# A change to a kernel

A Trainium2 kernel in raw Bass. Each change is traced through the code before it is run; then its result is given, and at the end why.

## The inputs

From the reference program:

~~~python
D_MODEL = 1024
BATCH = 1
SEQ = 1024
DEPTH = 1
N_META = 16
EPS = 1e-6
ATT_HEADS = 8
Q_LORA = 384
KV_LORA = 256
QK_NOPE = 128
QK_ROPE = 64
V_HEAD = 128
ROPE_THETA = 10000.0
ATT_WIDTH = ATT_HEADS * V_HEAD
Q_BLOCK = 128
SSM_HEADS = 16
SSM_HEAD_DIM = 64
SSM_WIDTH = SSM_HEADS * SSM_HEAD_DIM
SSM_GROUPS = 2
SSM_HEADS_PER_GROUP = SSM_HEADS // SSM_GROUPS
SSM_STATE = 128
CONV_K = 4
CHUNK = 128
CONV_DIM = SSM_WIDTH + 2 * SSM_GROUPS * SSM_STATE
MIX_WIDTH = ATT_WIDTH + SSM_WIDTH
D_FF = 4 * D_MODEL
IN_SPLITS = (Q_LORA, KV_LORA, QK_ROPE, SSM_WIDTH, CONV_DIM, SSM_HEADS)
IN_WIDTH = sum(IN_SPLITS)
IN_OFFSETS = tuple(int(v) for v in np.cumsum(IN_SPLITS)[:-1])
kernel_name = "hymba_mla_ssd_sandwich_layer"
_drawn_inputs = setup_inputs
def setup_inputs(seed: int = 0) -> dict:
    key = jax.random.key(seed)
    ks = jax.random.split(key, 24)
    f32 = jnp.float32
    def nrm(k, shape, fan_in):
        return jax.random.normal(k, shape, f32) * (fan_in ** -0.5)
    def gain(k, shape):
        return 1.0 + 0.05 * jax.random.normal(k, shape, f32)
    dt0 = jnp.exp(jax.random.uniform(ks[10], (DEPTH, SSM_HEADS), f32) * (jnp.log(0.1) - jnp.log(0.001)) + jnp.log(0.001))
    return {
        "x": jax.random.normal(ks[0], (BATCH, SEQ, D_MODEL), f32),
        "meta_tokens": jax.random.normal(ks[1], (N_META, D_MODEL), f32),
        "norm_mix_pre": gain(ks[2], (DEPTH, D_MODEL)),
        "w_in": nrm(ks[3], (DEPTH, D_MODEL, IN_WIDTH), D_MODEL),
        "q_a_norm": gain(ks[4], (DEPTH, Q_LORA)),
        "w_q_up": nrm(ks[5], (DEPTH, Q_LORA, ATT_HEADS * (QK_NOPE + QK_ROPE)), Q_LORA),
        "kv_a_norm": gain(ks[6], (DEPTH, KV_LORA)),
        "w_kv_up": nrm(ks[7], (DEPTH, KV_LORA, ATT_HEADS * (QK_NOPE + V_HEAD)), KV_LORA),
        "conv_w": nrm(ks[8], (DEPTH, CONV_K, CONV_DIM), CONV_K),
        "conv_b": 0.01 * jax.random.normal(ks[9], (DEPTH, CONV_DIM), f32),
        "dt_bias": dt0 + jnp.log(-jnp.expm1(-dt0)),
        "a_log": jnp.log(jax.random.uniform(ks[11], (DEPTH, SSM_HEADS), f32, 1.0, 16.0)),
        "d_skip": gain(ks[12], (DEPTH, SSM_HEADS)),
        "ssm_norm": gain(ks[13], (DEPTH, SSM_WIDTH)),
        "w_out": nrm(ks[14], (DEPTH, MIX_WIDTH, D_MODEL), MIX_WIDTH),
        "norm_mix_post": gain(ks[15], (DEPTH, D_MODEL)),
        "norm_mlp_pre": gain(ks[16], (DEPTH, D_MODEL)),
        "w_mlp_up": nrm(ks[17], (DEPTH, D_MODEL, D_FF), D_MODEL),
        "w_mlp_down": nrm(ks[18], (DEPTH, D_FF, D_MODEL), D_FF),
        "norm_mlp_post": gain(ks[19], (DEPTH, D_MODEL)),
    }
def setup_inputs(seed=0):
    import zlib
    import numpy as np
    out = dict(_drawn_inputs(seed))
    spreads = {}
    factors = {'q_a_norm': 8.0, 'kv_a_norm': 8.0, 'conv_b': 39.329, 'd_skip': 8.0, 'ssm_norm': 8.0}
    for name, (base, spread) in spreads.items():
        noise = np.random.default_rng([zlib.crc32(name.encode()), seed]).standard_normal(out[name].shape)
        drawn = base * np.exp(spread * noise) if base else spread * noise
        out[name] = __import__('jax').numpy.asarray(drawn.astype(out[name].dtype))
    for name, factor in factors.items():
        out[name] = (out[name] * factor).astype(out[name].dtype)
    return out
~~~

## The kernel

This version passes the check below. Parts that the changes do not touch are left out, as marked.

~~~python
import numpy as np
import concourse.bass as bass
from concourse import mybir
F32 = mybir.dt.float32
F32R = mybir.dt.float32r
BF16 = mybir.dt.bfloat16
ALU = mybir.AluOpType
ACT = mybir.ActivationFunctionType
AX = mybir.AxisListType
P = 128
D = 1024
SEQ = 1024
# ... lines 13 to 15 left out
NT = SEQ // P
QL, KVL, ROPE, NOPE, VH = 384, 256, 64, 128, 128
HEADS = 8
SSMW, GROUPS, STATE, SH, SHD = 1024, 2, 128, 16, 64
CONVW = SSMW + 2 * GROUPS * STATE
DFF = 4096
# ... lines 22 to 26 left out
RING = 16
# ... lines 28 to 31 left out
        self.nc, self.of = nc, {}
# ... lines 33 to 38 left out
        self.of = {n: s for n, s in self.of.items() if n in keep}
# ... lines 40 to 52 left out
PARAM = {}
_at = 0
for _n, _w in (("pre", KD), ("mlp", KD), ("qa", QL // P), ("kva", KVL // P), ("convw", 4 * CONVW // P), ("convb", CONVW // P)):
    PARAM[_n] = _at
    _at += _w
NPARAM = _at
O_RING = 6144
# ... lines 60 to 63 left out
O_DCOL = O_DT - 64
# ... lines 65 to 67 left out
F_KEPT = ("A11", "A12", "A22", "S1", "S2", "S3", "S4")
# ... lines 69 to 73 left out
    k.nc, k.io, k.sem, m = nc, io, Sems(nc), Map(nc)
# ... lines 75 to 77 left out
    k.par, o = m.at("par", [P, NPARAM], F32, o)
# ... lines 79 to 123 left out
def cut_block(pool, k, fam, n, width, turn=0, by_stages=0, at=None):
    pool.wait_ge(k.sem(f"{fam}_landed{n % STAGES}"), 16 * (n // STAGES + 1) + by_stages)
    src = k.stage[:, n % STAGES, 0:width]
    slot = n % RING if at is None else at
    hi, lo = k.whi[:, slot, 0:width], k.wlo[:, slot, 0:width]
# ... lines 129 to 131 left out
def cut_hi(act, k, fam, n, at=None):
    act.wait_ge(k.sem(f"{fam}_landed{n % STAGES}"), 16 * (n // STAGES + 1))
    slot = n % RING if at is None else at
    act.activation(k.whi[:, slot, :], k.stage[:, n % STAGES, :], ACT.Copy).then_inc(k.sem(fam + "_hi"), 1)
def cut_lo(dve, k, fam, n, at=None):
    slot = n % RING if at is None else at
# ... lines 138 to 149 left out
    for n, (src, dst, name) in enumerate(((k.wq_f, k.wq, "a_q_in"), (k.wk_f, k.wk, "a_k_in"))):
# ... lines 151 to 153 left out
        a, hi, lo = (x[:, :, :].rearrange("p a b -> p (a b)") for x in (src, *dst))
# ... lines 155 to 159 left out
    a, hi, lo = (x[:, :, :, :].rearrange("p a u b -> p (a u b)") for x in (k.wv_f, *k.wv))
# ... lines 161 to 164 left out
def phase_norm(k):
    nc, sem, m, ps, io = k.nc, k.sem, k.map, k.ps, k.io
# ... lines 167 to 176 left out
    junk, _ = m.at("x_junk", [P, D], F32, o)
# ... lines 178 to 183 left out
    own_cols, _ = m.at("cols", [P, 2 * KD], F32, O_DCOL)
    k.dcol, k.wcol = own_cols[:, 0:KD], own_cols[:, KD:2 * KD]
    k.rrow, _ = m.at("r_row", [P, POS], F32, O_RROW)
# ... lines 187 to 283 left out
        for n, (bank, c0, w) in enumerate(RR):
# ... lines 285 to 288 left out
    def on_vector(dve):
        def stats():
            own = sem("rs1")
# ... lines 292 to 393 left out
        for bank, c0, w in RR:
# ... lines 395 to 408 left out
def rsqrt_after(dve, k, r, v, s, t, name, count, own, base=0):
# ... lines 410 to 445 left out
HEAD_USE = """
# ... lines 447 to 453 left out
def phase_project(k):
    nc, sem, m, ps, io, hT = k.nc, k.sem, k.map, k.ps, k.io, k.hT
# ... lines 456 to 465 left out
    xdT, _ = m.at("xdT", [P, 2, SEQ], F32, o - 8 * SEQ)
# ... lines 467 to 554 left out
            eng.wait_ge(sem("z_done"), NT * (c - 4))
# ... lines 556 to 597 left out
                sp.wait_ge(sem("xt2_out"), q + 1)
# ... lines 599 to 662 left out
                    pe.wait_ge(sem("xt2_out"), f)
# ... lines 664 to 747 left out
                mm.then_inc(sem("z_done"), 1)
                if g == 11:
                    dt_sums()
        pe.wait_ge(sem("xt2_out"), NXT)
        pe.wait_ge(sem("p_diff"), 2)
        pe.wait_ge(sem("z_done"), 2 * NT)
# ... lines 754 to 807 left out
    def on_scalar(act):
        def out_x(f, part):
            act.wait_ge(sem("x_turned"), 3 * f + part + 1)
            src = ps[:, 6, :].rearrange("p (a b) -> p a b", b=P) if part == 0 else ps[0:META, 6, 0:P]
            if f < KD:
                if part == 0 and f >= 2:
                    act.wait_ge(sem(f"xt_sent{f % 2}"), 32 * (f // 2))
                dst = xt[:, f % 2, 0:4, :] if part == 0 else xt[0:META, f % 2, NT, :]
                act.activation(dst, src, ACT.Copy).then_inc(sem(f"xt{part}_out"), 1)
            else:
                if f > KD:
                    act.wait_ge(sem("btm_sent" if part == 2 else "bt_sent"), 32 * (f - KD))
                dst = bt[0][:, 0:4, :] if part == 0 else bt[0][0:META, NT, :]
# ... lines 821 to 995 left out
            dve.tensor_scalar(cks[0:rows, t, :], ps[0:rows, t % 4, 0:KVL + ROPE], r_in[0:rows, t:t + 1], None, ALU.mult).then_inc(sem("ck_raw"), 1)
            dve.tensor_scalar(k.dt[0:rows, t, :], ps[0:rows, t % 4, KVL + ROPE:KVL + ROPE + SH], r_in[0:rows, t:t + 1], None, ALU.mult).then_inc(sem("ck_out"), 1)
        def scaled_z(g):
            dve.wait_ge(sem("z_done"), g + 1)
# ... lines 1000 to 1201 left out
    hi, lo = (x[:, q % 2, :, :].rearrange("p a b -> p (a b)") for x in k.wl)
    dve.tensor_tensor(lo, k.ps[:, bank, :], hi.bitcast(F32), ALU.subtract).then_inc(k.sem("s_wlo"), 1)
def phase_attend(k):
    nc, sem, m, ps, io = k.nc, k.sem, k.map, k.ps, k.io
# ... lines 1206 to 1227 left out
    both_at, _ = m.at("s_aT", [P, 2, 2, KD, P], F32R, o_prob - 2 * KD * P * 4)
# ... lines 1229 to 1252 left out
    def turn_bank(b, i, more=True):
# ... lines 1254 to 1259 left out
        c0, w = TC[c]
# ... lines 1261 to 1336 left out
        sp.wait_ge(sem("fresh"), 1)
# ... lines 1338 to 1376 left out
    def on_gpsimd(pool):
# ... lines 1378 to 1382 left out
        def weighted(p):
# ... lines 1384 to 1388 left out
            by = lambda x: x[:, t, 4 * j:4 * j + 4].unsqueeze(2).broadcast_to([P, 4, SHD])
# ... lines 1390 to 1416 left out
                pool.sem_clear(sem(FIRST_USE[-1])).then_inc(sem("fresh"), 1)
# ... lines 1418 to 1438 left out
        for e in range(2):
            if e:
                pool.wait_ge(sem("s_sel"), e)
            pool.tensor_tensor(k.sel[:, :, e, 64 * e:64 * e + 64], k.pick[:, :].bitcast(F32).unsqueeze(2).broadcast_to([P, 4, 64]),
                               k.zero[:, 0:4].unsqueeze(2).broadcast_to([P, 4, 64]), ALU.add).then_inc(sem("s_sel"), 1)
        pool.wait_ge(sem("p_xwhi"), 1)
        for g in range(GROUPS):
            own = slice(512 * g, 512 * g + 512)
            pool.tensor_tensor(k.xh0[1][0:META, own], xwm[:, own], k.xh0[0][0:META, own].bitcast(F32), ALU.subtract).then_inc(sem("p_xwlo"), 1)
        pool.wait_ge(sem("s_run_lo"), 1)
        for q in range(SH // 4):
            if q:
                pool.wait_ge(sem("s_run"), q)
            pool.tensor_tensor(k.run[0][:, 4 * q:4 * q + 4, :], k.turned[:, 0, :].bitcast(F32).unsqueeze(1).broadcast_to([P, 4, P]),
                               k.heads[:, 4 * q:4 * q + 4].unsqueeze(2).broadcast_to([P, 4, P]), ALU.mult).then_inc(sem("s_run"), 1)
# ... lines 1454 to 1459 left out
    def on_tensor(pe):
# ... lines 1461 to 1525 left out
        def turn(h, b, more=True):
# ... lines 1527 to 1617 left out
        pe.wait_ge(sem("fresh"), 1)
# ... lines 1619 to 1632 left out
    def on_scalar(act):
        def high(h, b, more=True):
            for i, (_, p0, np_) in of_block(b):
                act.wait_ge(sem("a_t"), NB * h + i + 1)
                act.activation(pT[0][:, p0:p0 + np_, P * (b % 4):P * (b % 4) + P],
                               ps[:, turn_bank(b, i, more), 0:P * np_].rearrange("p (a b) -> p a b", b=P), ACT.Copy).then_inc(sem("a_t_hi"), 1)
# ... lines 1639 to 1647 left out
        def piece(h, u, n, bank=None):
            act.wait_ge(sem("a_proj"), PIECES * h + n + 1)
            for src, dst in evacs(n, u, piece_bank(n) if bank is None else bank):
                act.activation(dst[0], src, ACT.Copy).then_inc(sem("a_e_hi"), 1)
        def values(i, n):
            act.wait_ge(sem("a_vproj"), VPIECES * i + n + 1)
            src, dst = evac_v(n)
            act.activation(dst[0], src, ACT.Copy).then_inc(sem("a_v_hi"), 1)
# ... lines 1656 to 1708 left out
        act.wait_ge(sem("fresh"), 1)
# ... lines 1710 to 1719 left out
    def on_vector(dve):
# ... lines 1721 to 1735 left out
        def low(h, b, more=True):
# ... lines 1737 to 1744 left out
        def piece(h, u, n, bank=None):
            e = evacs(n, u, piece_bank(n) if bank is None else bank)
            dve.wait_ge(sem("a_e_hi"), NE * h + n + 1)
            for src, dst in e:
                dve.tensor_tensor(dst[1], src, dst[0].bitcast(F32), ALU.subtract).then_inc(sem("a_e_lo"), 1)
        def values(i, n):
            dve.wait_ge(sem("a_v_hi"), VPIECES * i + n + 1)
            src, dst = evac_v(n)
            dve.tensor_tensor(dst[1], src, dst[0].bitcast(F32), ALU.subtract).then_inc(sem("a_v_lo"), 1)
# ... lines 1754 to 1824 left out
        dve.wait_ge(sem("fresh"), 1)
# ... lines 1826 to 1839 left out
GRP = 512
SUB = 256
FIRST_SUB, SUBS = GRP // SUB, DFF // SUB
FT = GRP // P
HALF = RING // 2
LAST = NT - 1
UP = 2 * FT
STEPS = 14
SLOTS = 8
def phase_rest(k):
    nc, sem, m, ps, io = k.nc, k.sem, k.map, k.ps, k.io
# ... lines 1851 to 1855 left out
    o_f1 = o
    o_acc = o_f1 + 8 * SEQ * 4
    slot = lambda n: O_RING + 4096 * n
    def plain(name, shape, o):
        return m.at(name, shape, F32, o)[0]
# ... lines 1861 to 1863 left out
    QA, QB, QC, QD = (plain("t_" + n, Q4, slot(4 + 2 * i)) for i, n in enumerate("abcd"))
    T1 = [x[:, 0:4, 512:1024] for x in HM]
    T2 = split("t2", Q4, slot(0), slot(2))
# ... lines 1867 to 1883 stand in the diff
    W_RAW = [plain(f"dw{i}_raw", [P, 512], x + 2048) for i, x in enumerate(O_W)]
# ... lines 1885 to 1894 stand in the diff
    def w_source(n):
        return room4[:, n % STAGES, :] if n >= FAR else k.stage[:, n % STAGES, :]
# ... lines 1897 to 1904 left out
    assert o <= o_f1
    o_gT = o_f1
# ... lines 1907 to 1909 left out
    assert o == o_acc
    eb, o = m.at("eb", [P, SSMW], F32, o + 320)
    mixs, o = m.at("mixs", [P, D], F32, o)
# ... lines 1913 to 1917 left out
    mix, o = m.at("m_mix", [P, 2, D], F32, o_xw)
    assert o <= o_acc
    wrow, _ = m.at("m_wrow", [P, D], F32, k.o_relu)
    junk, o = m.at("m_junk", [P, D], F32, o_gT)
# ... lines 1922 to 1929 left out
    h, o = m.at("m_h", [P, 2, D], F32, o_acc + 320)
    hn, o = m.at("m_hn", [P, 2, D], F32, o)
# ... lines 1932 to 1943 left out
    nth_mix = {x: i for i, x in enumerate(MIXES)}
    mix_half = {(t, c): 1 - c if (t, c) in ((LAST, 0), (LAST - 1, 1)) else c for t, c in MIXES}
    nth_half = {x: sum(mix_half[y] == mix_half[x] for y in MIXES[:i]) for i, x in enumerate(MIXES)}
    UNITS = [(0, 0), (1, 0), (0, 1), (1, 1)] + [(t, c) for t in range(2, NT - 2) for c in range(2)] + [(NT - 2, 0), (NT - 1, 0), (NT - 2, 1), (NT - 1, 1)]
    unit = {u: i for i, u in enumerate(UNITS)}
    FIRST_MM = {(0, 0): (0, 1), (1, 0): (6, 7), (0, 1): (5, 2), (1, 1): (4, 3)}
    def unit_banks(i):
        return FIRST_MM[UNITS[i]] if i < 4 else ((6, 7), (0, 1))[i % 2]
    FUSED = (0, 1, NT - 2, NT - 1)
# ... lines 1953 to 1955 left out
    stat = {x: i for i, x in enumerate(STATS)}
    up = io["w_mlp_up"][0].rearrange("(k p) (g n) -> g k p n", p=P, n=GRP)
    down = io["w_mlp_down"][0].rearrange("(g j p) (c n) -> g j c p n", p=P, j=FT, n=512)
    up_q = io["w_mlp_up"][0].rearrange("(i k p) (g e n) -> g e i p k n", i=2, p=P, e=2, n=P)
# ... lines 1960 to 1967 left out
    PRODUCTS = ("A11", "S1", "S2", "S4", "S3", "A12", "A22")
    MOVING = {"A11": B11, "S1": T1, "S2": T2, "S4": B22, "S3": T3, "A12": B21, "A22": T4}
# ... lines 1970 to 1978 stand in the diff
        return ps[:, 4 * (i % 2) + which, :]
    DOWN = (("A11", "B11"), ("A12", "B21"), ("S2", "T2"), ("S1", "T1"), ("S3", "T3"), ("S4", "B22"), ("A22", "T4"))
# ... lines 1981 to 1983 left out
    def nth_sum(q):
        return PAIRS * SUMMED.index(q // PAIRS) + q % PAIRS + 1
# ... lines 1986 to 1991 left out
    def on_sync(sp):
# ... lines 1993 to 2030 left out
        def store_h(t):
            sp.wait_ge(sem("m_h"), t + 1)
            sp.dma_start(rows(io["out"][0], t), h[:, t % 2, :]).then_inc(sem(f"m_sent{t % 2}"), 16)
# ... lines 2034 to 2102 left out
        def next_tile(t):
            if t < NT:
                sp.wait_ge(sem("m_mm"), used_before(t))
# ... lines 2106 to 2110 left out
        for t in range(NT):
            if t < 2:
                sp.wait_ge(sem("m_weighted"), t + 1)
# ... lines 2114 to 2118 left out
            if t + 2 < NT:
                if t >= 2:
                    load_mix(t + 2)
                sp.wait_ge(sem("m_hn"), t + 1)
                sp.wait_ge(sem(f"m_sent{t % 2}"), 16 * (t // 2 + 1))
                load_h(t + 2)
            if t == 0:
                up_blocks(0, STAGES)
# ... lines 2127 to 2136 stand in the diff
            for n in range(n0, n1):
                j, h = FIRST[n]
                if (j % 2, h) != (0, 1):
                    sp.wait_ge(sem("v_sq"), n + 1)
                    store_tile(j // 2, {(0, 0): "A11", (1, 0): "A12", (1, 1): "A22"}[j % 2, h], first_tile(n))
        def store_sums(g, done):
            for u, q in enumerate(("S1", "S2", "S3", "S4")):
                sp.wait_ge(sem("f_sum"), done + u + 1)
                store_tile(g, q, (fa if g != 1 else fb)[:, F_TILES.index(q), :])
        def down_f(q):
            p, g = q // PAIRS, q % PAIRS
            sp.dma_start(F_RAW[q % SLOTS][:, :], k.d_f[F_KEPT.index(DOWN[p][0]), g]).then_inc(sem(f"f_in{q % SLOTS}"), 16)
# ... lines 2149 to 2153 left out
            sp.dma_start(W_RAW[q % SLOTS][:, :], down_q[g, j, c]).then_inc(sem(f"w_in{q % SLOTS}"), 16)
        sp.wait_ge(sem("v_cut"), HALF - EARLY)
# ... lines 2156 to 2181 stand in the diff
                sp.wait_ge(sem("v_up"), UP + 7 * i + 3)
                for q in range(4, 6):
                    down_f(q)
                    down_w(q)
                sp.wait_ge(sem("v_up"), UP + 7 * i + 5)
# ... lines 2187 to 2207 stand in the diff
            store_tile(g, "S4", ftile("S4"))
        for q in range(SLOTS, ALL):
            sp.wait_ge(sem("d_used"), q - SLOTS + 1)
            if q == PAIRS - 2:
                sp.wait_ge(sem("f_sent"), 16 * len(F_KEPT) * (PAIRS - 1))
            down_f(q)
            down_w(q)
            if q == 3 * PAIRS:
                sp.dma_start(e_wrow[:, :], io["norm_mlp_post"][0].partition_broadcast(P)).then_inc(sem("e_w_in"), 16)
                sp.dma_start(e_h[:, :], rows(io["out"][0], LAST)).then_inc(sem("m_h_in0"), 16)
# ... lines 2218 to 2221 left out
        for c in (1, 0):
            sp.wait_ge(sem("e_half"), 2 - c)
            sp.dma_start(half(rows(io["out"][0], LAST), c), c_low[:, 3, c, :]).then_inc(sem("m_sent0"), 16)
        sp.wait_ge(sem("e_sent"), 16 * LAST)
        sp.wait_ge(sem("m_sent0"), 16 * NT // 2 + 32)
    def on_gpsimd(pool):
# ... lines 2228 to 2235 left out
        def chunk(t):
# ... lines 2237 to 2246 left out
            if t == 1:
                for q in range(SH // 4):
                    pool.tensor_tensor(run[1][:, 4 * q:4 * q + 4, :], k.turned[:, 1, :].bitcast(F32).unsqueeze(1).broadcast_to([P, 4, P]),
                                       k.heads[:, 4 * q:4 * q + 4].unsqueeze(2).broadcast_to([P, 4, P]), ALU.mult).then_inc(sem("s_run1"), 1)
# ... lines 2251 to 2257 left out
        def early_cut(n):
            pool.wait_ge(sem(f"v_landed{n % STAGES}"), 16)
            src, hi, lo = k.stage[:, n, :], early[:, n, 0, :], early[:, n, 1, :]
            pool.tensor_tensor(src, src, col(k, "mlp", n).broadcast_to([P, 512]), ALU.mult).then_inc(sem("e_step"), 1)
            pool.wait_ge(sem("e_step"), 2 * n + 1)
            pool.tensor_tensor(hi, src, k.zero[:, 0:1].broadcast_to([P, 512]), ALU.add).then_inc(sem("e_step"), 1)
            pool.wait_ge(sem("e_step"), 2 * n + 2)
            pool.tensor_tensor(lo, src, hi.bitcast(F32), ALU.subtract).then_inc(sem("e_cut"), 1)
# ... lines 2266 to 2295 stand in the diff
            pool.wait_ge(sem("v_sq"), count)
            pool.tensor_tensor(at("S1"), at("A21"), at("A22"), ALU.add).then_inc(own, 1)
            pool.wait_ge(own, base + 1)
            pool.tensor_tensor(at("S2"), at("S1"), at("A11"), ALU.subtract).then_inc(own, 1)
# ... lines 2300 to 2316 stand in the diff
            for g in range(PAIRS // 2 * u, PAIRS // 2 * u + PAIRS // 2):
                pool.tensor_tensor(t1buf[:, g, :], b12buf[:, g, :], t1buf[:, g, :], ALU.subtract).then_inc(sem("d_t1"), 1)
# ... lines 2319 to 2334 left out
        for u in range(2):
            pool.wait_ge(sem(f"m_sent{u}"), 16 * NT // 2)
        for t in range(LAST):
            pool.wait_ge(sem("e_scaled"), t + 1)
            pool.dma_start(rows(io["out"][0], t), whole_row(c_top if t < 4 else c_low, t % 4), accum_op=ALU.add).then_inc(sem("e_sent"), 16)
    def on_tensor(pe):
# ... lines 2341 to 2456 left out
        def mm_unit(i):
# ... lines 2458 to 2483 left out
            mm.then_inc(sem("m_mm"), 1)
        def turn(t):
            pe.wait_ge(sem("m_hn"), t + 1)
            if t < 2:
                pe.wait_ge(sem("m_add"), 4)
            else:
                pe.wait_ge(sem("m_lo"), 2 * t - 2)
            for c in range(2):
# ... lines 2492 to 2494 left out
                mm.then_inc(sem("m_turned"), 1)
        def up_bank(n):
            j, h = FIRST[n]
            at = slice(512 * h, 512 * h + 512)
            if n < FT:
                pe.wait_ge(sem("m_add"), len(UNITS) - 1 + n // 2)
            for kk in range(KD):
# ... lines 2502 to 2509 left out
                if n == UP - 1 and kk == 3:
                    mm.then_inc(sem("m_mm"), 1)
            mm.then_inc(sem("v_up"), 1)
        def product(i, n):
# ... lines 2514 to 2517 left out
            if q == "A11":
                pe.wait_ge(sem("v_sq"), (6, 8)[i] if i < 2 else UP + 4 * (i - 1))
            if i == 0 and q in ("S1", "S2", "S3", "A22"):
                pe.wait_ge(sem("x_tlo"), 2 * ("S1", "S2", "S3", "A22").index(q) + 2)
# ... lines 2522 to 2525 left out
            fresh, last = q in ("A11", "S1", "A12"), q in ("S4", "A12", "A22")
# ... lines 2527 to 2530 left out
            mm.then_inc(sem("v_up"), 1)
# ... lines 2532 to 2541 left out
        def down_products():
            pe.wait_ge(sem("fresh"), 2)
            for p in range(len(DOWN)):
                if p == 0:
                    pe.wait_ge(sem("v_sq"), UP + 4 * (STEPS - 1))
                elif p == 1:
                    pe.wait_ge(sem("v_sq"), UP + 4 * STEPS)
# ... lines 2549 to 2579 left out
        pe.wait_ge(sem("m_lo"), 2 * FT)
# ... lines 2581 to 2585 left out
        for n in range(3, UP):
            if n == FT:
                pe.wait_ge(sem("m_lo"), 2 * NT)
# ... lines 2589 to 2593 left out
    def on_scalar(act):
# ... lines 2595 to 2696 left out
        def scaled(t):
            i = stat[2, t]
            act.wait_ge(sem("m_rs"), 5 * i + 5)
            if t >= 2:
                act.wait_ge(sem("m_turned"), 2 * t - 2)
            act.activation(hn[:, t % 2, :], h[:, t % 2, :], ACT.Copy, scale=r[:, i:i + 1]).then_inc(sem("m_hn"), 1)
        def high_tile(t):
            if t == 0:
                act.wait_ge(sem("s_sent"), 32 * NT)
            for c in range(2):
                act.wait_ge(sem("m_turned"), 2 * t + c + 1)
                act.activation(HM[0][:, 4 * c:4 * c + 4, P * t:P * t + P], ps[:, TURN_BANKS[t % 2][c], :].rearrange("p (a b) -> p a b", b=P),
                               ACT.Copy).then_inc(sem("m_hi"), 1)
        def up_cuts(n0, n1):
            for n in range(n0, n1):
                act.wait_ge(sem(f"v_landed{n % STAGES}"), 16 * (n // STAGES + 1))
                act.activation(k.whi[:, n - EARLY, :], k.stage[:, n % STAGES, :], ACT.Copy, scale=col(k, "mlp", n)).then_inc(sem("v_hi"), 1)
        def first_relu(n):
            act.wait_ge(sem("v_up"), n + 1)
            act.activation(first_tile(n), ps[:, FIRST_BANK[n], :], ACT.Relu).then_inc(sem("v_relu"), 1)
# ... lines 2717 to 2722 left out
        scaled(0)
        square(2, 1)
        root(2, 1)
        scaled(1)
        for t in range(2, NT - 2):
# ... lines 2728 to 2732 left out
            scaled(t)
        high_tile(NT - 4)
        act.wait_ge(sem("m_mm"), unit[NT - 1, 0] + 1)
# ... lines 2736 to 2741 left out
        scaled(NT - 2)
# ... lines 2743 to 2746 left out
        scaled(NT - 1)
        def table_high(n, c):
            x, src = TABLES[n]
            if n == 2:
                act.wait_ge(sem("x_tlo"), 2 + c + 1)
# ... lines 2752 to 2761 stand in the diff
        def relu(i, n):
            q, bank, with_kept = RESULTS[n]
            if n == 0:
                act.wait_ge(sem("f_sent"), 16 * len(F_KEPT) * (FIRST_SUB + i - 1))
            if with_kept is None:
                act.wait_ge(sem("v_up"), UP + 7 * i + 7)
            else:
                act.wait_ge(sem("x_sum"), 3 * i + n + 1)
            act.activation(ftile(q), sub_bank(i, bank), ACT.Relu).then_inc(sem("v_relu"), 1)
# ... lines 2771 to 2780 stand in the diff
        for c in range(2):
            table_high(0, c)
        first_relu(7)
        for n in range(1, 4):
            for c in range(2):
                table_high(n, c)
            if n == 1:
# ... lines 2788 to 2802 stand in the diff
            act.wait_ge(sem(f"f_in{s}"), 16 * (q // SLOTS + 1))
            act.activation(F_AT[s][0][:, :], F_RAW[s][:, :], ACT.Copy).then_inc(sem("d_fhi"), 1)
# ... lines 2805 to 2813 left out
        def keep(p, bank, dst):
            act.wait_ge(sem("d_used"), PAIRS * (p + 1))
            for t in range(4):
                act.activation(dst(t), ps[:, bank + t, :], ACT.Copy).then_inc(sem("d_keep"), 1)
        act.wait_ge(sem("fresh"), 2)
        count_e = [0]
        def row_square(src, width, t, column):
# ... lines 2821 to 2823 left out
            act.activation(e_junk[:, 0:width], src, ACT.Square, accum_out=ss[:, column:column + 1]).then_inc(sem("e_sq"), 1)
        for q in range(ALL):
            if q == PAIRS + SLOTS + 1:
                act.wait_ge(sem("f_sent"), 16 * len(F_KEPT) * (PAIRS - 1))
# ... lines 2828 to 2830 left out
            if q == 4 * PAIRS + SLOTS + 1:
                keep(3, LOW, lambda t: c_low[:, t, 1, :])
            if 5 * PAIRS + SLOTS + 2 <= q < 5 * PAIRS + SLOTS + 6:
# ... lines 2834 to 2836 left out
                row_square(c_low[:, t, 1, :], 512, t, 8 + t)
            if 6 * PAIRS + SLOTS + 2 <= q < 6 * PAIRS + SLOTS + 6:
                t = q - (6 * PAIRS + SLOTS + 2)
                act.wait_ge(sem("d_add"), 8 + t + 1)
                row_square(whole_row(c_top, t), D, t, t)
            down_high(q)
        def root(n, own):
            act.wait_ge(sem("e_v"), n + 1)
            act.activation(s_[:, own], v[:, own], ACT.Sqrt).then_inc(sem("e_root"), 1)
# ... lines 2846 to 2850 left out
    def on_vector(dve):
# ... lines 2852 to 2859 left out
        def skipped(t, q):
# ... lines 2861 to 2863 left out
            for e in range(2):
                own = slice(64 * e, 64 * e + 64)
                dst = y[own, t % 2, 2 * P * q:2 * P * q + 2 * P].rearrange("p (r l) -> p r l", l=P)
                src = ps[own, 2 + q % 2, :].rearrange("p (r e l) -> p r e l", r=2, e=2)[:, :, e, :]
# ... lines 2868 to 2945 left out
        def add(i):
            t, c = UNITS[i]
            dve.wait_ge(sem("m_mm"), i + 1)
# ... lines 2949 to 2956 left out
        def stats(q, t):
# ... lines 2958 to 2960 left out
            rsqrt_before(dve, k, v[:, one_of], ss[:, one_of], 1.0 / D, "m_v", 1)
# ... lines 2962 to 2965 left out
        def low_tile(t):
            for c in range(2):
                dve.wait_ge(sem("m_hi"), 2 * t + c + 1)
                hi, lo = (x[:, 4 * c:4 * c + 4, P * t:P * t + P] for x in HM)
                dve.tensor_tensor(lo, ps[:, TURN_BANKS[t % 2][c], :].rearrange("p (a b) -> p a b", b=P), hi.bitcast(F32),
                                  ALU.subtract).then_inc(sem("m_lo"), 1)
        def up_cuts(n0, n1):
            for n in range(n0, n1):
                dve.wait_ge(sem("v_hi"), n + 1 - EARLY)
                dve.scalar_tensor_tensor(k.wlo[:, n - EARLY, :], k.stage[:, n % STAGES, :], col(k, "mlp", n), k.whi[:, n - EARLY, :].bitcast(F32),
                                         ALU.mult, ALU.subtract).then_inc(sem("v_cut"), 1)
        def first_square(n):
            dve.wait_ge(sem("v_relu"), n + 1)
# ... lines 2979 to 2985 stand in the diff
            for c in range(2):
                part = slice(2 * c, 2 * c + 2)
                if n:
                    dve.wait_ge(sem("x_tstep"), 2 * n + c - 1)
                x, y = whole(*a, c) if b is None else (a[:, part, :], b[:, part, :])
                dve.tensor_tensor(dst[:, part, :], x, y, op).then_inc(sem("x_tstep"), 1)
# ... lines 2992 to 2994 left out
            dve.wait_ge(sem("x_thi"), 2 * n + c + 1)
            dve.tensor_tensor(x[1][:, part, :], src[:, part, :], x[0][:, part, :].bitcast(F32), ALU.subtract).then_inc(sem("x_tlo"), 1)
# ... lines 2997 to 3003 stand in the diff
            dve.wait_ge(sem("v_up"), UP + 7 * i + 4 + n)
            dve.tensor_tensor(sub_bank(i, bank), sub_bank(i, X if bank == V else bank), kept_at[:, with_kept, :], ALU.add).then_inc(sem("x_sum"), 1)
        def squared(i, n):
            q, bank, with_kept = RESULTS[n]
            dve.wait_ge(sem("v_relu"), UP + 4 * i + n + 1)
            dve.tensor_tensor(ftile(q), sub_bank(i, bank), ftile(q), ALU.mult).then_inc(sem("v_sq"), 1)
        def summed_tile(i, n):
            dst, a, b, op, need = (("S1", "A21", "A22", ALU.add, 2), ("S2", "S1", "A11", ALU.subtract, 3), ("S3", "A11", "A21", ALU.subtract, 3),
                                   ("S4", "A12", "S2", ALU.subtract, 4))[n]
            dve.wait_ge(sem("v_sq"), UP + 4 * i + need)
            if dst in ("S2", "S4"):
                dve.wait_ge(sem("f_sum"), UP + 4 * i + (1 if dst == "S2" else 2))
# ... lines 3016 to 3036 stand in the diff
            dve.wait_ge(sem("m_add"), unit[t, 1] + 1)
            if t == 0:
                dve.wait_ge(sem("m_w_in"), 16)
            if t >= 2:
                dve.wait_ge(sem("m_turned"), 2 * t - 2)
            dve.tensor_tensor(hn[:, t % 2, :], mix[:, t % 2, :], wrow[:, :], ALU.mult).then_inc(sem("m_weighted"), 1)
        def fused(t):
            i = stat[1, t]
            dve.wait_ge(sem("m_weighted"), FUSED.index(t) + 1)
# ... lines 3046 to 3077 left out
        low_tile(NT - 3)
        stats(2, NT - 2)
        add(unit[NT - 1, 1])
# ... lines 3081 to 3104 stand in the diff
        for c in range(2):
            table_low(0, c)
        first_square(7)
# ... lines 3108 to 3110 left out
        for i in range(STEPS):
# ... lines 3112 to 3121 left out
        dve.wait_ge(sem("fresh"), 2)
        def added(p, bank, dst, kept_by):
            dve.wait_ge(sem("d_used"), PAIRS * (p + 1))
            dve.wait_ge(sem("d_keep"), kept_by)
            for t in range(4):
                dve.tensor_tensor(dst(t), ps[:, bank + t, :], dst(t), ALU.add).then_inc(sem("d_add"), 1)
        for q in range(ALL):
            if q == 2 * PAIRS + SLOTS + 1:
                added(1, LOW, lambda t: c_top[:, t, 0, :], 4)
            if q == 5 * PAIRS + SLOTS + 1:
                added(4, TOP, lambda t: c_low[:, t, 1, :], 12)
# ... lines 3133 to 3135 left out
        def row_rsqrt(n, own):
            rsqrt_after(dve, k, r[:, own], v[:, own], s_[:, own], t_[:, own], "e_root", n + 1, "e_rs", 5 * n)
# ... lines 3138 to 3140 left out
        rsqrt_before(dve, k, v[:, top], ss[:, top], 1.0 / D, "e_v", 1)
        low_v = v[:, 8:12]
        rsqrt_before(dve, k, low_v, ss[:, 8:12], 1.0 / D, "e_half_v", 1)
        row_rsqrt(0, top)
        for t in range(4):
            row = whole_row(c_top, t)
            dve.scalar_tensor_tensor(row, row, r[:, t:t + 1], e_wrow[:, :], ALU.mult, ALU.mult).then_inc(sem("e_scaled"), 1)
        dve.tensor_tensor(c_low[:, 3, 1, :], c_low[:, 3, 1, :], half(e_wrow, 1), ALU.mult).then_inc(sem("e_last"), 1)
        dve.wait_ge(sem("e_half_v"), 1)
        for t in range(4):
            own = slice(4 + t, 5 + t)
            dve.wait_ge(sem("e_sq"), 8 + t + 1)
            dve.scalar_tensor_tensor(v[:, own], ss[:, own], 1.0 / D, v[:, 8 + t:9 + t], ALU.mult, ALU.add).then_inc(sem("e_v"), 1)
            if t < 3:
                row_rsqrt(t + 1, own)
                dve.scalar_tensor_tensor(c_low[:, t, 0, :], ps[:, TOP + t, :], r[:, own], half(e_wrow, 0), ALU.mult, ALU.mult).then_inc(sem("e_part"), 1)
                dve.scalar_tensor_tensor(c_low[:, t, 1, :], c_low[:, t, 1, :], r[:, own], half(e_wrow, 1), ALU.mult, ALU.mult).then_inc(sem("e_scaled"), 1)
            else:
                dve.tensor_tensor(c_low[:, 3, 0, :], ps[:, TOP + 3, :], half(e_wrow, 0), ALU.mult).then_inc(sem("e_last"), 1)
                row_rsqrt(t + 1, own)
                dve.wait_ge(sem("e_last"), 2)
                dve.wait_ge(sem("m_h_in0"), 16 * NT // 2 + 16)
                for c in (1, 0):
                    dve.scalar_tensor_tensor(c_low[:, 3, c, :], c_low[:, 3, c, :], r[:, own], half(e_h, c), ALU.mult, ALU.add).then_inc(sem("e_half"), 1)
    return on_sync, on_gpsimd, on_tensor, on_scalar, on_vector
def build(nc, io):
# ... lines 3167 to 3170 left out
    k.sem.share(HEAD_USE, DOWN_USE)
# ... lines 3172 to 3174 left out
    with nc.Block() as block:
        @block.sync
        def _(sp):
# ... lines 3178 to 3182 left out
        def _(pool):
# ... lines 3184 to 3188 left out
        def _(pe):
# ... lines 3190 to 3194 left out
        def _(act):
# ... lines 3196 to 3200 left out
        def _(dve):
# ... lines 3202 to 3230 left out
def _declare(nc, arrays):
    io = {n: nc.dram_tensor(n, a.shape, mybir.dt.from_np(a.dtype), kind="ExternalInput").ap() for n, a in arrays.items()}
    io["out"] = nc.dram_tensor("out", (1, SEQ, D), F32, kind="ExternalOutput").ap()
# ... lines 3234 to 3242 left out
~~~

## The check

Each version is built for the chip and then run in the instruction-level simulator with its race detector on. The run must end, and the outputs must be finite and agree with the reference within bounds. A version can fail by a data race, a semaphore race, a deadlock, NaN or inf, wrong values, a read of memory that it has not written, or a refusal by the build. The simulator fills memory that was never written with NaN and refuses most reads of bytes that still belong to an earlier tile. The race detector takes semaphore waits and drains, with what follows from them, as order. Queue order serves between TensorE's matmuls and transposes, except in the row-tile case below; on another engine it does not order a compute instruction's write after an earlier compute instruction's read, whatever the distance. It also counts as data races, when nothing orders them, two engines on one PSUM bank and 32-partition quadrant, reads included; two matmuls from different row tiles of one tiling mode into one bank and quadrant; and two Pool instructions in which different Q7 cores both read or both write the same 16 partitions, the cores being counted from each operand's start partition. A wait on an engine's compute instruction covers its earlier compute instructions. Most reads of SBUF or PSUM bytes last written under another tensor's name are refused, padding included.

## Change 1, to the kernel above

~~~diff
--- before.py
+++ after.py
@@ -1867,17 +1867,23 @@
     T3 = split("t3", Q4, slot(4), slot(6))
     T4 = split("t4", Q4, slot(10), slot(8))
     TABLES = ((T1, QD), (T2, QA), (T3, QB), (T4, QC))
+    o_landing = o_acc
+    o_mats1 = o_acc + 8192
+    O_FA, O_FB = o_f1 + 8 * 2048, o_f1
     O_MATS = ({"A12": slot(12), "S2": slot(13), "S3": slot(14), "S4": slot(15), "A11": O_STAGE, "A22": O_STAGE + 4096, "S1": k.o_relu},
-              {q: o_acc + 4096 * i for i, q in enumerate(("A11", "A12", "S1", "S2", "S3", "S4", "A22"))})
+              {"S1": o_mats1, "S2": o_mats1 + 4096, "A11": o_mats1 + 8192, "A12": o_mats1 + 12288, "S3": o_mats1 + 16384,
+               "S4": O_FB + 6144, "A22": O_FB + 10240})
     mats = [{q: pair(f"w{q}_{u}", [P, 4, P], x)[0] for q, x in O_MATS[u].items()} for u in range(2)]
-    raws = [{q: plain(f"r{q}_{u}", [P, 4, P], x + 2048) for q, x in O_MATS[u].items()} for u in range(2)]
-    o_mats_end = o_acc + 7 * 4096
-    O_FA, O_FB = o_f1 + 8 * 2048, o_f1
+    sums = [{q: plain(f"r{q}_{u}", [P, 4, P], x + 2048) for q, x in O_MATS[u].items()} for u in range(2)]
+    QUARTERS = {"A11": (0, 0), "A12": (0, 1), "A21": (1, 0), "A22": (1, 1)}
+    landing = {q: plain(f"land{q}", [P, 4, P], o_landing + 2048 * i) for i, q in enumerate(QUARTERS)}
+    first_in = {q: sums[0]["S3" if q == "A21" else q] for q in QUARTERS}
+    o_mats_end = o_mats1 + 5 * 4096
     fa, fb = plain("fa", [P, 8, 512], O_FA), plain("fb", [P, 8, 512], O_FB)
     kept_at = plain("f_kept", [P, 3, 512], O_FB)
     o_set0 = slot(12)
-    O_F = [o_set0, o_set0 + 4096, o_set0 + 8192, O_FB + 6144, slot(0), slot(1), slot(3), slot(5)]
-    O_W = [o_set0 + 12288, o_set0 + 16384, o_set0 + 20480, O_FB + 10240, o_mats_end, slot(2), slot(4), slot(6)]
+    O_F = [o_set0, o_set0 + 4096, o_set0 + 8192, o_landing, slot(0), slot(1), slot(3), slot(5)]
+    O_W = [o_set0 + 12288, o_set0 + 16384, o_set0 + 20480, o_landing + 4096, o_mats_end, slot(2), slot(4), slot(6)]
     F_AT = [pair(f"df{i}_", [P, 512], x)[0] for i, x in enumerate(O_F)]
     F_RAW = [plain(f"df{i}_raw", [P, 512], x + 2048) for i, x in enumerate(O_F)]
     W_AT = [pair(f"dw{i}_", [P, 512], x)[0] for i, x in enumerate(O_W)]
@@ -1885,10 +1891,10 @@
     t1buf = plain("d_t1", [P, PAIRS, 512], O_R)
     b12buf = plain("d_b12", [P, PAIRS, 512], O_R + PAIRS * 2048)
     c_top = plain("c_top", [P, 4, 2, 512], O_FA)
-    c_low = plain("c_low", [P, 4, 2, 512], o_acc)
-    e_wrow = plain("e_wrow", [P, D], o_acc + 16384)
-    e_junk = plain("e_junk", [P, D], o_acc + 16384 + 4096)
-    e_h = plain("e_h", [P, D], o_acc + 16384 + 8192)
+    c_low = plain("c_low", [P, 4, 2, 512], o_mats1)
+    e_wrow = plain("e_wrow", [P, D], o_mats1 + 16384)
+    e_junk = plain("e_junk", [P, D], O_FB + 6144)
+    e_h = plain("e_h", [P, D], O_FB + 10240)
     run, state, sth, es = k.run, k.state, k.sth, k.es
     room4, _ = m.at("w_last", [P, STAGES, 512], F32, O_R)
     FAR = 2 * RING - STAGES
@@ -1970,9 +1976,12 @@
     X, Y, Z, V = 0, 1, 2, 3
     BANK_OF = {"A11": X, "S1": Y, "S2": X, "S4": Y, "S3": X, "A12": Z, "A22": X}
     RESULTS = (("A21", Y, 2), ("A22", V, 1), ("A11", Z, 0), ("A12", X, None))
-    HIGHS = ("A11", "S1", "S2", "S3", "A12", "S4", "A22")
-    LOWS = {"A11": ("x_plo", 0), "S1": ("x_plo", 1), "S2": ("x_plo", 2), "S4": ("x_plo", 3), "S3": ("x_dlo", 0), "A12": ("x_dlo", 1), "A22": ("x_dlo", 2)}
+    HIGHS = ("A22", "S1", "A11", "S2", "S3", "A12", "S4")
+    RAW_NEED = {"A22": 3, "S1": 3, "A11": 4, "S2": 5, "S3": 6, "A12": 8, "S4": 8}
+    LOWS = {"A11": ("x_plo", 0), "S1": ("x_plo", 1), "S2": ("x_plo", 2), "S4": ("x_plo", 3), "A22": ("x_dlo", 0), "S3": ("x_dlo", 1), "A12": ("x_dlo", 2)}
     EACH_LOW = {"x_plo": 4, "x_dlo": 3}
+    def unsplit(i, q):
+        return sums[i % 2][q] if q[0] == "S" else first_in[q] if i == 0 else landing[q]
     def ftile(q):
         return fa[:, F_TILES.index(q), :]
     def sub_bank(i, which):
@@ -2127,10 +2136,8 @@
             if t == NT - 4:
                 up_blocks(STAGES, 2 * STAGES)
         def load_quarter(i, q):
-            e, half_k = {"A11": (0, 0), "A12": (0, 1), "S3": (1, 0), "A22": (1, 1)}[q]
-            if i >= 2:
-                sp.wait_ge(sem("v_up"), UP + 7 * (i - 2) + PRODUCTS.index(q) + 1)
-            sp.dma_start(raws[i % 2][q][:, :, :], up_q[FIRST_SUB + i, e, half_k]).then_inc(sem(f"x_q{i % 2}"), 16)
+            e, half_k = QUARTERS[q]
+            sp.dma_start(unsplit(i, q)[:, :, :], up_q[FIRST_SUB + i, e, half_k]).then_inc(sem("x_q1" if i else "x_q0"), 16)
         def store_tile(g, q, src):
             sp.dma_start(k.d_f[F_KEPT.index(q), g], src).then_inc(sem("f_sent1" if g == 1 else "f_sent"), 16)
         def store_first(n0, n1):
@@ -2156,26 +2163,25 @@
         load_quarter(0, "A11")
         load_quarter(0, "A22")
         sp.wait_ge(sem("m_mm"), len(UNITS))
-        load_quarter(0, "S3")
+        load_quarter(0, "A21")
         load_quarter(0, "A12")
+        for u in range(2):
+            sp.wait_ge(sem(f"m_sent{u}"), 16 * NT // 2)
+        sp.wait_ge(sem("m_hn"), NT)
+        for q in ("A21", "A22", "A11", "A12"):
+            load_quarter(1, q)
         store_first(0, 6)
         store_sums(1, 0)
-        sp.wait_ge(sem("v_up"), UP)
-        for u in range(2):
-            sp.wait_ge(sem(f"m_sent{u}"), 16 * NT // 2)
-        for q in ("S3", "A22", "A11", "A12"):
-            load_quarter(1, q)
         store_first(6, 8)
         store_sums(0, 4)
         for i in range(STEPS):
             g = FIRST_SUB + i
             done = UP + 4 * i
-            more = i + 2 < STEPS
-            if more:
-                load_quarter(i + 2, "A11")
             if i == STEPS - 1:
                 sp.wait_ge(sem("fresh"), 2)
                 sp.wait_ge(sem("v_up"), UP + 7 * i)
+                sp.wait_ge(sem("x_plo"), 4 * STEPS)
+                sp.wait_ge(sem("x_dlo"), 3 * STEPS)
                 for q in range(4):
                     down_f(q)
                     down_w(q)
@@ -2187,21 +2193,22 @@
                 for q in range(6, SLOTS):
                     down_f(q)
                     down_w(q)
-            if more:
-                load_quarter(i + 2, "S3")
+            if i + 2 < STEPS:
+                sp.wait_ge(sem("x_plo"), 4 * (i + 1) + 1)
+                load_quarter(i + 2, "A21")
+                load_quarter(i + 2, "A11")
+                sp.wait_ge(sem("x_dlo"), 3 * (i + 1) + 3)
+                load_quarter(i + 2, "A22")
+                load_quarter(i + 2, "A12")
             sp.wait_ge(sem("v_sq"), done + 2)
             store_tile(g, "A22", ftile("A22"))
             sp.wait_ge(sem("f_sum"), done + 1)
             store_tile(g, "S1", ftile("S1"))
-            if more:
-                load_quarter(i + 2, "A12")
             sp.wait_ge(sem("v_sq"), done + 3)
             store_tile(g, "A11", ftile("A11"))
             for u, q in ((1, "S2"), (2, "S3")):
                 sp.wait_ge(sem("f_sum"), done + u + 1)
                 store_tile(g, q, ftile(q))
-            if more:
-                load_quarter(i + 2, "A22")
             sp.wait_ge(sem("v_sq"), done + 4)
             store_tile(g, "A12", ftile("A12"))
             sp.wait_ge(sem("f_sum"), done + 4)
@@ -2266,30 +2273,41 @@
         for t in range(2, NT - 2):
             early_cut(t - 2)
             residual(t)
-        def weights(i):
-            w, own = raws[i % 2], sem("x_raw")
-            def scaled(q):
-                c0 = PARAM["mlp"] + (4 if q in ("A12", "A22") else 0)
-                by = k.par[:, c0:c0 + 4].unsqueeze(2).broadcast_to([P, 4, P])
-                pool.tensor_tensor(w[q][:, :, :], w[q][:, :, :], by, ALU.mult).then_inc(own, 1)
-            def combined(dst, a, b, op, need):
-                pool.wait_ge(own, 8 * i + need)
-                pool.tensor_tensor(w[dst][:, :, :], w[a][:, :, :], w[b][:, :, :], op).then_inc(own, 1)
-            pool.wait_ge(sem(f"x_q{i % 2}"), 64 * (i // 2) + 64)
-            scaled("S3")
-            scaled("A22")
+        def weights_begun(i):
+            own = sem("x_raw")
+            if i:
+                pool.wait_ge(sem("x_q1"), 64 * i)
+            else:
+                pool.wait_ge(sem("x_q0"), 64)
+            if i == 1:
+                pool.wait_ge(sem("m_turned"), 2 * NT)
             if i >= 2:
                 pool.wait_ge(sem("v_up"), UP + 7 * (i - 1))
-            combined("S1", "S3", "A22", ALU.add, 2)
-            scaled("A11")
-            combined("S2", "S1", "A11", ALU.subtract, 4)
-            combined("S3", "A11", "S3", ALU.subtract, 5)
-            scaled("A12")
-            combined("S4", "A12", "S2", ALU.subtract, 7)
+            scaled(i, "A21")
+            scaled(i, "A22")
+            pool.wait_ge(own, 8 * i + 2)
+            pool.tensor_tensor(sums[i % 2]["S1"][:, :, :], unsplit(i, "A21")[:, :, :], unsplit(i, "A22")[:, :, :], ALU.add).then_inc(own, 1)
+            scaled(i, "A11")
+            pool.wait_ge(own, 8 * i + 4)
+            pool.tensor_tensor(sums[i % 2]["S2"][:, :, :], sums[i % 2]["S1"][:, :, :], unsplit(i, "A11")[:, :, :], ALU.subtract).then_inc(own, 1)
+        def scaled(i, q):
+            c0 = PARAM["mlp"] + 4 * QUARTERS[q][1]
+            by = k.par[:, c0:c0 + 4].unsqueeze(2).broadcast_to([P, 4, P])
+            pool.tensor_tensor(unsplit(i, q)[:, :, :], unsplit(i, q)[:, :, :], by, ALU.mult).then_inc(sem("x_raw"), 1)
+        def weights_ended(i):
+            own = sem("x_raw")
+            if i == 1:
+                pool.wait_ge(sem("v_up"), UP)
+                pool.wait_ge(sem("f_sent1"), 16 * len(F_KEPT))
+            pool.wait_ge(own, 8 * i + 5)
+            pool.tensor_tensor(sums[i % 2]["S3"][:, :, :], unsplit(i, "A11")[:, :, :], unsplit(i, "A21")[:, :, :], ALU.subtract).then_inc(own, 1)
+            scaled(i, "A12")
+            pool.wait_ge(own, 8 * i + 7)
+            pool.tensor_tensor(sums[i % 2]["S4"][:, :, :], unsplit(i, "A12")[:, :, :], sums[i % 2]["S2"][:, :, :], ALU.subtract).then_inc(own, 1)
             for q in ("A11", "S1", "S2", "S4"):
                 pool.wait_ge(sem("x_hi"), 7 * i + HIGHS.index(q) + 1)
                 hi, lo = mats[i % 2][q]
-                pool.tensor_tensor(lo[:, :, :], w[q][:, :, :], hi[:, :, :].bitcast(F32), ALU.subtract).then_inc(sem("x_plo"), 1)
+                pool.tensor_tensor(lo[:, :, :], unsplit(i, q)[:, :, :], hi[:, :, :].bitcast(F32), ALU.subtract).then_inc(sem("x_plo"), 1)
         def first_sums(f, count, base):
             own = sem("f_sum")
             at = lambda q: f[:, F_TILES.index(q), :]
@@ -2300,17 +2318,22 @@
             pool.tensor_tensor(at("S3"), at("A11"), at("A21"), ALU.subtract).then_inc(own, 1)
             pool.wait_ge(own, base + 2)
             pool.tensor_tensor(at("S4"), at("A12"), at("S2"), ALU.subtract).then_inc(own, 1)
-        pool.wait_ge(sem("m_mm"), len(UNITS))
-        pool.wait_ge(sem("m_weighted"), len(FUSED))
-        pool.wait_ge(sem("m_hn"), NT)
-        for n in HEAD_USE[:-1]:
-            pool.sem_clear(sem(n))
-        pool.sem_clear(sem(HEAD_USE[-1])).then_inc(sem("fresh"), 1)
-        weights(0)
+        weights_begun(0)
+        weights_ended(0)
+        weights_begun(1)
         first_sums(fb, 6, 0)
         first_sums(fa, 8, 4)
-        for i in range(1, STEPS):
-            weights(i)
+        weights_ended(1)
+        for i in range(2, STEPS):
+            if i == 4:
+                pool.wait_ge(sem("m_mm"), len(UNITS))
+                pool.wait_ge(sem("m_weighted"), len(FUSED))
+                pool.wait_ge(sem("m_hn"), NT)
+                for n in HEAD_USE[:-1]:
+                    pool.sem_clear(sem(n))
+                pool.sem_clear(sem(HEAD_USE[-1])).then_inc(sem("fresh"), 1)
+            weights_begun(i)
+            weights_ended(i)
         pool.wait_ge(sem("fresh"), 2)
         for u in range(2):
             pool.wait_ge(sem(f"t_in{u}"), 16 * PAIRS)
@@ -2752,10 +2775,10 @@
             if n == 3:
                 act.wait_ge(sem("x_tlo"), c + 1)
             act.activation(x[0][:, 2 * c:2 * c + 2, :], src[:, 2 * c:2 * c + 2, :], ACT.Copy).then_inc(sem("x_thi"), 1)
-        def weights_high(i, names):
+        def weights_high(i, *names):
             for q in names:
-                act.wait_ge(sem("x_raw"), 8 * i + {"A11": 4, "S1": 3, "S2": 5, "S3": 6, "A12": 8, "S4": 8, "A22": 8}[q])
-                act.activation(mats[i % 2][q][0][:, :, :], raws[i % 2][q][:, :, :], ACT.Copy).then_inc(sem("x_hi"), 1)
+                act.wait_ge(sem("x_raw"), 8 * i + RAW_NEED[q])
+                act.activation(mats[i % 2][q][0][:, :, :], unsplit(i, q)[:, :, :], ACT.Copy).then_inc(sem("x_hi"), 1)
         def kept(i, n):
             act.wait_ge(sem("v_up"), UP + 7 * i + n + 1)
             act.activation(kept_at[:, n, :], sub_bank(i, BANK_OF[PRODUCTS[n]]), ACT.Copy).then_inc(sem("x_kept"), 1)
@@ -2771,10 +2794,12 @@
         first_relu(0)
         first_relu(1)
         high_tile(NT - 2)
-        weights_high(0, HIGHS)
         first_relu(2)
         high_tile(NT - 1)
-        for n in range(3, 7):
+        weights_high(0, *HIGHS[:4])
+        first_relu(3)
+        weights_high(0, *HIGHS[4:])
+        for n in range(4, 7):
             first_relu(n)
         act.wait_ge(sem("x_tstep"), 16)
         act.wait_ge(sem("m_mm"), len(UNITS) + 1)
@@ -2788,15 +2813,20 @@
                 act.wait_ge(sem("f_sent1"), 16 * len(F_KEPT))
             kept(0, n - 1)
         for i in range(STEPS):
+            more = i + 1 < STEPS
             if i:
-                for n in range(3):
-                    kept(i, n)
-            if i + 1 < STEPS:
-                weights_high(i + 1, HIGHS[:4])
-            relu(i, 0)
-            if i + 1 < STEPS:
-                weights_high(i + 1, HIGHS[4:])
-            for n in range(1, 4):
+                kept(i, 0)
+            if more:
+                weights_high(i + 1, "A22", "S1", "A11")
+            if i:
+                kept(i, 1)
+            if more:
+                weights_high(i + 1, "S2", "S3")
+            if i:
+                kept(i, 2)
+            if more:
+                weights_high(i + 1, "A12", "S4")
+            for n in range(4):
                 relu(i, n)
         def down_high(q):
             s, p, g = q % SLOTS, q // PAIRS, q % PAIRS
@@ -2979,7 +3009,7 @@
             dve.tensor_tensor(first_tile(n), ps[:, FIRST_BANK[n], :], first_tile(n), ALU.mult).then_inc(sem("v_sq"), 1)
         def whole(i, h, c):
             return [x[:, 4 * i + 2 * c:4 * i + 2 * c + 2, 512 * h:512 * h + 512].bitcast(F32) for x in HM]
-        TABLE_STEPS = ((QA, (1, 1), None, ALU.add), (QB, (0, 1), None, ALU.add), (QC, (0, 0), None, ALU.add), (QD, QB, QC, ALU.subtract),
+        TABLE_STEPS = ((QC, (0, 0), None, ALU.add), (QA, (1, 1), None, ALU.add), (QB, (0, 1), None, ALU.add), (QD, QB, QC, ALU.subtract),
                        (QB, QA, QB, ALU.subtract), (QA, QB, QC, ALU.add), (QC, (1, 0), None, ALU.add), (QC, QC, QA, ALU.subtract))
         def table_step(n):
             dst, a, b, op = TABLE_STEPS[n]
@@ -2997,7 +3027,7 @@
         def weight_low(i, q):
             dve.wait_ge(sem("x_hi"), 7 * i + HIGHS.index(q) + 1)
             hi, lo = mats[i % 2][q]
-            dve.tensor_tensor(lo[:, :, :], raws[i % 2][q][:, :, :], hi[:, :, :].bitcast(F32), ALU.subtract).then_inc(sem("x_dlo"), 1)
+            dve.tensor_tensor(lo[:, :, :], unsplit(i, q)[:, :, :], hi[:, :, :].bitcast(F32), ALU.subtract).then_inc(sem("x_dlo"), 1)
         def total(i, n):
             q, bank, with_kept = RESULTS[n]
             dve.wait_ge(sem("x_kept"), 3 * i + with_kept + 1)
@@ -3016,21 +3046,19 @@
             dve.tensor_tensor(ftile(dst), ftile(a), ftile(b), op).then_inc(sem("f_sum"), 1)
         def up_sub(i):
             more = i + 1 < STEPS
+            if more:
+                weight_low(i + 1, "A22")
+                weight_low(i + 1, "S3")
+                weight_low(i + 1, "A12")
             total(i, 0)
+            total(i, 1)
             squared(i, 0)
-            if more:
-                weight_low(i + 1, "S3")
-            total(i, 1)
             squared(i, 1)
             summed_tile(i, 0)
-            if more:
-                weight_low(i + 1, "A12")
             total(i, 2)
             squared(i, 2)
             summed_tile(i, 1)
             summed_tile(i, 2)
-            if more:
-                weight_low(i + 1, "A22")
             squared(i, 3)
             summed_tile(i, 3)
         def weighted(t):
@@ -3081,24 +3109,25 @@
         weighted(NT - 1)
         stats(1, NT - 1)
         fused(NT - 1)
+        dve.wait_ge(sem("m_mm"), len(UNITS))
+        table_step(0)
         stats(2, NT - 1)
         first_square(0)
         first_square(1)
         low_tile(NT - 2)
         first_square(2)
         low_tile(NT - 1)
+        dve.wait_ge(sem("m_lo"), 2 * NT)
+        table_step(1)
         first_square(3)
-        dve.wait_ge(sem("m_lo"), 2 * NT)
-        table_step(0)
-        table_step(1)
-        for q in ("S3", "A12", "A22"):
+        table_step(2)
+        for q in ("A22", "S3", "A12"):
             weight_low(0, q)
-        table_step(2)
+        table_step(3)
         first_square(4)
-        table_step(3)
         table_step(4)
+        table_step(5)
         first_square(5)
-        table_step(5)
         table_step(6)
         first_square(6)
         table_step(7)
~~~

### Trace

1. Hunks in order.
- Layout: `landing` is four 2048-byte quarters at `o_acc`; `mats[1]` moves to `o_mats1 = o_acc+8192` plus `O_FB+6144/10240`; down slot 3, `c_low`, `e_wrow`, `e_junk` and `e_h` move.
- Tables: `HIGHS`, `RAW_NEED`, `LOWS`, `unsplit`.
- Sync: loads use `x_q0` for step 0 and `x_q1` afterwards, gated by `m_sent*`/`m_hn`, then by `x_plo`/`x_dlo`.
- Pool: `weights` is split in two around `first_sums`; the HEAD_USE clears move to i == 4.
- Scalar: the highs are interleaved with `kept`; the relus come last.
- Vector: table step order, lows first, `total(i,1)` earlier.

2. Addresses. `o_mats1+5*4096 = o_acc+28672`, the old `o_mats_end`. `mats[1]`: S1, S2, A11, A12, S3 fill five 4096-byte pieces. S4 takes `O_FB+6144..10240` and A22 takes `O_FB+10240..14336`, above `kept_at` (6144 bytes) and below `O_FA` at 16384. `c_low` is 16384 bytes at `o_mats1`; `e_wrow` ends exactly at `o_mats_end`, where W slot 4 begins. F3 and W3 fill the landing's 8192 bytes. No overlap among concurrent users.

3. Counts. Pool raises `x_raw` for A21 1, A22 2, S1 3, A11 4, S2 5, S3 6, A12 7, S4 8. `RAW_NEED` agrees. A22 needs 3 because S1 reads it, and A12 needs 8 because S4 reads it; this matters in step 0, where the low is written in place. Scalar issues A22, S1, A11, S2, S3, A12, S4, as in `HIGHS`. Vector lows A22, S3, A12 match `x_dlo` 0, 1, 2. Pool lows A11, S1, S2, S4 match `x_plo` 0..3.

4. Is the single landing overwritten early? Sync trip i=0 loads step 2 after `x_plo >= 5`, the low of A11 in step 1. Pool's S1, S2, S3 and S4 of step 1 come earlier on Pool, and that low waited `x_hi` 7+3, so the high of A11 is done. A21 and A11 are free. A22 and A12 follow `x_dlo >= 6`, behind `x_hi` 13. The middle trip i=6 waits `x_plo` 29 and `x_dlo` 24, likewise all of step 7. The last loading trip, i=11, fills step 13. Free at each trip.

5. `x_q1` counts 64 per step: step 1 waits 64, step 2 waits 128, step 13 waits 832. Step i+2's loads are issued only after Pool passed step i+1's full count, so two sets never mix under one wait.

6. Removed waits before `weights_begun(0)`: `m_mm`, `m_weighted`, `m_hn`. S1's sum goes to `k.o_relu+2048`, inside `wrow`, which `weighted(NT-1)` reads after the last `m_mm`. Does anything order them? Pool waits `x_q0 >= 64`. Sync's later loads follow `m_mm`, which is not enough by itself. However, no `store_h` lies between `sp.wait_ge(sem("v_cut"), HALF - EARLY)` and the old `m_sent` waits for all NT tiles, so all NT stores precede the quarter loads. `store_h(7)` waits `m_h >= 8`, and `fused(7)` waits `m_weighted` 4. The increment of `m_h` is left out, but an h store with count t+1 needs tile 7's h. The `wrow` reads are ordered before the DMA and so before S1. The slots 12 to 15 are covered by the same `m_mm` wait as before.

7. Step 1 before `v_up >= UP`. The landing covers `h` (`o_acc+320..8512`) but for its last 320 bytes, and the 320 bytes below it. Sync waits both `m_sent` totals and `m_hn >= NT`, so stores, scaled reads and the statistics feeding them have ended. Pool's S1 and S2 sums land in `o_acc+10240..12288` and `14336..16384`, inside `hn` (8512..16704); `m_turned >= 2*NT` covers the PE reads. The S3 sum at `o_acc+26624` waits `v_up >= UP`. What lies above `hn` is left out, but those bytes keep that wait.

8. `fb` reuse. The high of A22 in step 1 writes `O_FB+10240`. Scalar already waited `f_sent1` for seven tiles before the `kept(0, n-1)` calls, and `weights_ended(1)` waits it too before the S4 sum. Vector lows follow through `x_hi`.

9. Reuse at i >= 2: `v_up >= UP+7*(i-1)` stands before the first `x_raw` increment, so every sum, high and low of step i follows all products of step i-2.

10. Same-queue hazard on Pool: S4 reads the S2 sum, then the low of S2 rewrites these bytes after `x_hi` 7i+4, which implies only `x_raw` 5. The former wait, 7i+3, implied the same 5, with the same instructions between. The order of this pair is neither weakened nor strengthened by the diff, and the former version was accepted with it; it remains a small doubt.

11. Table steps. `QC=(0,0)` now runs after `m_mm` and before `m_lo >= 16`. It reads tiles 0..3 of `HM`, written by Vector itself, so queue order is not enough. `low_tile(5)` earlier waited `m_hi` 12, behind `m_turned` 12, behind PE's `m_lo >= 8` in `turn(5)`. Tiles 0..3 are therefore complete. QC was formerly written while up banks 4 to 7 still ran, so those weights are not in slots 8 and 9; the output weights are closed by `m_mm`. Step 3 reads QC and QB behind `x_tstep` 5 and 6, which covers QC (2) and the first half of QB (5). The algebra is unchanged.

12. Deadlock, start: Scalar's first four highs need `x_raw` 5, given by `weights_begun(0)`; the rest follow `first_relu(3)`, and `weights_ended(0)` produces 8 before waiting on `x_hi`. Vector has finished `first_square(3)` before its lows. `weights_begun(1)` needs `x_q1` and `m_turned`, neither dependent on Pool's later sums. Sync issues these loads before `store_first`. `weights_ended(1)` waits `f_sent1`, fed by `first_sums(fb)` earlier on Pool.

13. Deadlock, steady: at step i Scalar puts highs of i+1 before `kept(i,1)`. They need Pool's `v_up >= UP+7i`, products of i-1 only, and loads issued in sync trip i-1 before its stores. `relu(i,0)` needs stores of step i-1, already reachable. Vector's lows need `kept(i,2)`, product 3, which needs no total of step i. No cycle appears.

14. PSUM: `total(i,1)` reads X and writes V while `relu(i,0)` reads Y. `squared(i,0)` reads Y while `relu(i,1)` reads V. The banks differ.

15. End: trip 13 waits `v_up` UP+91, `x_plo` 56 and `x_dlo` 42 before filling set 0 and the landing. `e_h`, `e_junk` and `c_low` reuse `mats[1]` only behind later `d_used` progress.

16. Clears at i == 4 keep their three waits. The new `m_hn` wait on sync precedes the loads of step 1, and Pool's `m_turned` wait is earlier on its own queue. All DOWN users wait `fresh >= 2`.

17. No fault is established. The riskiest new access is Pool's S1 sum over `wrow`, closed by `sp.wait_ge(sem("m_h"), t + 1)` ahead of the quarter loads. Hidden aliases near `o_acc` remain the residual risk. The forecast is a pass.

Verdict before the run: it passes the check (chance of passing: 77 in 100).

### Result

The version passed the check. It also gave the right result on a Trainium2 chip.

## Why change 1 passed

A near version failed with a data race:

~~~text
RaceCondition: Single-core race (core 0)
WRITE(landA21_228) without proper synchronization with prior op READ(m_h_305) which is Activation instruction #728, but this WRITE is only synchronized with Activation instructions through #727. The current op is SDMA packets on HWDGE queue of SP (qSPDynamicHW) engines 0,1,2,3,4,5,6,7,8,9,10,11,12,13,14,15 (#635 on engine 0).
Prior Instruction I-13860 : ACT Activation wait:S[xt2_out]>=15 out=[dt.float32@m_junk_304_set:[[1024, 128], [1, 1024]], dt.float32@stat0_51_set+15:[[24, 128], [1, 1]]] in=[dt.float32@m_h_305_set+1024:[[2048, 128], [1, 1024]], 0, 1, 0] func=ActivationFunctionType.Square  update:S[xt2_out]++1
[cut]
~~~

From that version to this one:

~~~diff
--- before.py
+++ after.py
@@ -2168,4 +2168,5 @@
         for u in range(2):
             sp.wait_ge(sem(f"m_sent{u}"), 16 * NT // 2)
+        sp.wait_ge(sem("m_hn"), NT)
         for q in ("A21", "A22", "A11", "A12"):
             load_quarter(1, q)
~~~

The change places `landing` at `o_acc`, over `m_h`, which starts at `o_acc + 320`. `landA21` covers bytes 4096 to 6144 from `o_acc`. The second `h` slot covers 4416 to 8512, so they overlap.

Waiting for both `m_sent` totals ends the stores of `h`, but ScalarE also reads `h` for its squares. The `m_sent` semaphores come from DMAs whose issue waits on `m_h`, raised before or beside those squares. They do not say that ScalarE has finished.

The near version's message shows this: the `landA21_228` DMA write has no order after I-13860, a Square reading `m_h_305_set+1024`, the second slot (likely tile 7). It was ordered only through Activation #727, and the read is #728.

The passing version adds `sp.wait_ge(sem("m_hn"), NT)`. The eighth `m_hn` increment is on `scaled(NT - 1)`. That instruction waits for `m_rs`, computed from the squares, and stands behind them on ScalarE. By the check's rule, a wait on an engine's compute instruction covers its earlier compute instructions, so it covers the Square and the last scaled read.

Later loads into the landing are held by `x_plo` at `4 * (i + 1) + 1` and `x_dlo` at `3 * (i + 1) + 3`, after the last readers of the quarters they overwrite.

The trace in hindsight. Step 7 decided it: it set the landing against `h` and named `m_hn >= NT` as covering "the statistics feeding them", exactly the near version's race.

Step 11 is false in "written by Vector itself": `high_tile` on ScalarE writes `HM[0]`, and VectorE writes `HM[1]`. Its chain through `m_hi` 12 and `m_lo` 8 still covers both for tiles 0 to 3.

Step 17 ranked `wrow` above the `h` overlap; the near run shows the latter was one wait from failing.

The result settles the doubt of step 10 for this check: no race was reported on the S2 bytes. The `wrow` order in step 6 rests on the left-out increment of `m_h` and the left-out calls of `store_h`, and "What lies above `hn`" in step 7 on left-out allocations; neither gave a fault.

To carry over. When a DMA buffer is moved over a tile that several engines read, list every reader and check a wait for each; the completion of the tile's store does not cover a ScalarE statistic that reads the same tile.
